# A change to a kernel

A Trainium2 kernel in Tile. Each change is traced through the code before it is run; then its result is given, and at the end why.

## The inputs

From the reference program:

~~~python
D_MODEL = 1024
BATCH = 1
SEQ = 256
DEPTH = 2
GRID_W = 64
CTX_LEN = 256
NORM_EPS = 1e-6
ROPE_THETA = 10000.0
Q_BLOCK = 128
GDN_HEADS = 8
GDN_DK = 64
GDN_DV = 64
GDN_CONV = 5
GDN_CHUNK = 64
GDN_QK_W = GDN_HEADS * GDN_DK
GDN_V_W = GDN_HEADS * GDN_DV
MLA_HEADS = 8
MLA_NOPE = 64
MLA_ROPE = 32
MLA_V = 64
MLA_Q_LORA = 256
MLA_KV_LORA = 128
NA_HEADS = 8
NA_DIM = 64
NA_WIN_H = 8
NA_WIN_W = 16
NA_W = NA_HEADS * NA_DIM
GQA_HEADS = 8
GQA_KV_HEADS = 2
GQA_DIM = 64
D_FF = -(-(8 * D_MODEL) // (3 * 256)) * 256
EVEN_SPLITS = (2 * GDN_QK_W + GDN_V_W, GDN_V_W, 2 * GDN_HEADS, 2 * GDN_HEADS, MLA_Q_LORA, MLA_KV_LORA, MLA_ROPE)
ODD_SPLITS = (NA_W, NA_W, NA_W, GQA_HEADS * GQA_DIM, GQA_KV_HEADS * GQA_DIM, GQA_KV_HEADS * GQA_DIM)
IN_EVEN = sum(EVEN_SPLITS)
IN_ODD = sum(ODD_SPLITS)
MIX_EVEN = GDN_V_W + MLA_HEADS * MLA_V
MIX_ODD = NA_W + GQA_HEADS * GQA_DIM
N_EVEN = (DEPTH + 1) // 2
N_ODD = DEPTH // 2
HEAD_DIM = 64
ATTN_WIDTH = D_MODEL // 2
KV_HEADS = 2
def setup_inputs(seed=0):
    out = dict(first_inputs(seed))
    for name, value in second_inputs(seed + 1).items():
        if name != "x":
            out[name + "_2"] = value
    return out
def setup_inputs(seed=0):
    import zlib
    import numpy as np
    out = dict(_drawn_inputs(seed))
    spreads = {}
    factors = {'mla_q_norm': 4.703,
     'mla_kv_norm': 2.98,
     'na_rpb': 12.351,
     'gqa_q_norm': 4.458,
     'gqa_k_norm': 4.477,
     'conv_ln_b_2': 4.665,
     'gdn_out_norm': 2.921}
    for name, (base, spread) in spreads.items():
        noise = np.random.default_rng([zlib.crc32(name.encode()), seed]).standard_normal(out[name].shape)
        drawn = base * np.exp(spread * noise) if base else spread * noise
        out[name] = jnp.asarray(drawn.astype(out[name].dtype))
    for name, factor in factors.items():
        out[name] = (out[name] * factor).astype(out[name].dtype)
    return out
~~~

## The kernel

This version passes the check below. Parts that the changes do not touch are left out, as marked.

~~~python
import math
from contextlib import ExitStack
import numpy as np
import concourse.bass as bass
import concourse.tile as tile
from concourse import mybir
from concourse._compat import with_exitstack
F32 = mybir.dt.float32
FR = mybir.dt.float32r
BF = mybir.dt.bfloat16
I32 = mybir.dt.int32
AF = mybir.ActivationFunctionType
ALU = mybir.AluOpType
AX = mybir.AxisListType
PSUM = bass.MemoryType.PSUM
DRAM = bass.MemoryType.DRAM
D = 1024
S = 256
EPS = 1e-6
NEG = -1.0e30
def _consts():
    packs = {}
    def put(pack, name, a):
        a = np.asarray(a, np.float32).reshape(128, -1)
        packs.setdefault(pack, []).append((name, a))
# ... lines 26 to 43 left out
    def axial(rot):
        t = np.arange(S)
        n = rot // 4
        inv = (10000.0 ** (-(np.arange(n, dtype=np.float32)) / np.float32(n))).astype(np.float32)
        row = (t // 64).astype(np.float32)
        col = (t % 64).astype(np.float32)
        ang = np.concatenate([row[:, None] * inv, col[:, None] * inv], -1).astype(np.float32)
        cs, sn = np.cos(ang.astype(np.float64)), np.sin(ang.astype(np.float64))
        full = np.concatenate([cs, cs, -sn, sn], -1)
        return full.reshape(2, 128, 2 * rot).transpose(1, 0, 2)
# ... lines 54 to 79 left out
CONST, COFF = _consts()
class Ctx:
    pass
def load_const(K, pack, pool):
    t = sbt(K, [128, CONST[pack].shape[1]], F32, "const_" + pack, 1, pool)
    K.nc.gpsimd.dma_start(t, K.ins["const_" + pack])
    K.cst[pack] = t
def const(K, n):
    pack, a, b = COFF[n]
    return K.cst[pack][:, a:b]
def setup(K, tc, ctx, ins, out):
    K.nc = tc.nc
    K.tc = tc
    K.ins = ins
    K.out = out
    K.n = 0
    K.sb = ctx.enter_context(tc.tile_pool(name="sb", bufs=1))
    K.cur = K.sb
    K.dr = ctx.enter_context(tc.tile_pool(name="dr", bufs=1, space=DRAM))
    K.cst = {}
    K.open = []
    K.np = 2
    K.c = lambda n: const(K, n)
def nm(K, s="t"):
    K.n += 1
    return f"{s}{K.n}"
def sbt(K, shape, dt=F32, tag=None, bufs=1, pool=None):
    return (pool or K.sb).tile(shape, dt, name=nm(K, tag or "u"), tag=tag or nm(K, "one"), bufs=bufs)
def cut(K, shape, dt=F32, tag=None, bufs=1):
    return sbt(K, shape, dt, tag, bufs, K.cur)
class Pool:
    def __init__(self, K, name, side="left"):
        self.K, self.name, self.side = K, name, side
    def __enter__(self):
        K = self.K
        self.cm = K.tc.tile_pool(name=nm(K, self.name), bufs=1, reuse_waits="tile", side=self.side)
        p = self.cm.__enter__()
        self.old = K.cur
        K.cur = p
        return p
    def __exit__(self, *a):
        self.K.cur = self.old
        return self.cm.__exit__(*a)
def opened(K, name, side="left"):
    cm = K.tc.tile_pool(name=nm(K, name), bufs=1, reuse_waits="tile", side=side)
    p = cm.__enter__()
    K.open.append((p, cm))
    return p
def closed(K, p):
    for q, cm in K.open:
        if q is p:
            cm.__exit__(None, None, None)
class On:
    def __init__(self, K, pool):
        self.K, self.pool = K, pool
    def __enter__(self):
        self.old, self.K.cur = self.K.cur, self.pool
    def __exit__(self, *a):
        self.K.cur = self.old
class Banks:
    def __init__(self, K, kinds, alias=()):
        self.K, self.kinds, self.alias = K, kinds, dict(alias)
    def __enter__(self):
        K = self.K
        self.cm = K.tc.tile_pool(name=nm(K, "ps"), bufs=1, space=PSUM, reuse_waits="tile")
        K.ps = self.cm.__enter__()
        K.kinds, K.alias = self.kinds, self.alias
    def __exit__(self, *a):
        return self.cm.__exit__(*a)
def bank(K, kind):
    kind = K.alias.get(kind, kind)
    return K.ps.tile([128, 512], F32, name=nm(K, kind), tag=kind, bufs=K.kinds[kind])
def acc(K):
    return bank(K, "acc")
def aux(K):
    return bank(K, "aux")
KG = 2
class Weights:
    def __init__(self, K, pool, rb, hb, tag=""):
        self.K, self.tag = K, tag
        self.raws, self.parts, self.nr = [], [], 0
        self.pool = pool
        self.turn("V")
        self.add(pool, rb, hb)
    def turn(self, pattern, then=None):
        self.first = pattern if then else ""
        self.rest = then or pattern
        self.nt = 0
    def engine(self):
        n, self.nt = self.nt, self.nt + 1
        c = self.first[n] if n < len(self.first) else self.rest[(n - len(self.first)) % len(self.rest)]
        return self.K.nc.gpsimd if c == "P" else self.K.nc.vector
    def add(self, pool, rb, hb):
        self.raws.append((pool, rb))
        self.parts.append((pool, hb))
        self.order()
    def drop(self):
        self.raws.pop()
        self.parts.pop()
        self.order()
    def order(self):
        def spread(xs):
            at = [((i + 0.5) / n, j) for j, (_, n) in enumerate(xs) for i in range(n)]
            return [xs[j] for _, j in sorted(at)]
        self.ro, self.po = spread(self.raws), spread(self.parts)
    def tiles(self):
        K = self.K
        rp, rn = self.ro[self.nr % len(self.ro)]
        pp, pn = self.po[self.nr % len(self.po)]
        self.nr += 1
        return (sbt(K, [128, KG, 512], F32, "wraw", rn, rp), sbt(K, [128, KG, 512], FR, "whi" + self.tag, pn, pp),
                sbt(K, [128, KG, 512], FR, "wlo" + self.tag, pn, pp))
    def cut(self, raw, hi, lo, eng):
        self.K.nc.scalar.copy(hi, raw)
        (eng or self.engine()).tensor_tensor(lo, raw, hi.bitcast(F32), op=ALU.subtract)
    def load(self, w, kt0, nk, c0, wd, eng=None):
        raw, hi, lo = self.tiles()
        self.K.nc.sync.dma_start(raw[:, :nk, :wd],
                                 w[kt0 * 128:(kt0 + nk) * 128, c0:c0 + wd].rearrange("(k p) n -> p k n", p=128))
        self.cut(raw[:, :nk, :wd], hi[:, :nk, :wd], lo[:, :nk, :wd], eng)
        return hi, lo
    def load2(self, wa, wb, kt0, c0):
        raw, hi, lo = self.tiles()
        for i, w in enumerate((wa, wb)):
            self.K.nc.sync.dma_start(raw[:, :, i * 256:(i + 1) * 256],
                                     w[kt0 * 128:(kt0 + KG) * 128, c0:c0 + 256].rearrange("(k p) n -> p k n", p=128))
        self.cut(raw, hi, lo, None)
        return hi, lo
def split(K, hi, lo, src, hi_eng=None):
    nc = K.nc
    (hi_eng or nc.scalar.copy)(hi, src)
    nc.vector.tensor_tensor(lo, src, hi.bitcast(F32), op=ALU.subtract)
def newton(K, v, post=1.0, tag=""):
# ... lines 213 to 228 left out
def rsqrt(K, ss, scale, eps, post=1.0, tag=""):
    p, n = ss.shape[0], ss.shape[-1]
    v = sbt(K, [128, 1 if n == 1 else 64], F32, "rsv%d" % (n == 1) + tag, 2)[:, :n][:p]
    K.nc.vector.tensor_scalar(v, ss, float(scale), float(eps), op0=ALU.mult, op1=ALU.add)
    return newton(K, v, post, tag)
def rstd2(K, ss, tag=""):
    v = sbt(K, [128, 1], F32, "rsv1" + tag, 2)
    K.nc.vector.tensor_scalar(v, ss[:, 0:1], ss[:, 1:2], D * EPS, op0=ALU.add, op1=ALU.add)
    return newton(K, v, math.sqrt(D), tag)
def mod_begin(K):
# ... lines 239 to 251 left out
    K.grow = [[K.dr.tile([2, D], F32, name=f"grow{l}{i}") for i in range(2)] for l in range(2)]
    K.modc = [sbt(K, [128, 2, 48]) for l in range(2)]
def mod_chunk(K, W, pool, l, n, both=False, rows=1):
    nc = K.nc
    ps = bank(K, "gv")
    row = sbt(K, [5, 512], F32, "mrow", rows, pool)
    nc.gpsimd.dma_start(row[4:5, :], K.ins["b_mod"][l, n * 512:(n + 1) * 512].unsqueeze(0))
    for g in range(0, 8, KG):
        hi, lo = W.load(K.ins["w_mod"][l], g, KG, n * 512, 512, nc.gpsimd if both and g % 4 else None)
        for k in range(KG):
            kt = g + k
            nc.tensor.matmul(ps[:4, :], K.cl[:, kt, :], hi[:, k, :], start=(kt == 0), stop=False)
            nc.tensor.matmul(ps[:4, :], K.cl[:, kt, :], lo[:, k, :], start=False, stop=(kt == 7))
    nc.scalar.copy(row[:4, :], ps[:4, :])
    sec, half = divmod(n, 2)
    sel = K.c("sel")[:5, :]
    ps = bank(K, "gv")
    if sec in (2, 5):
        i = sec // 3
        g = sbt(K, [2, 512], F32, "mgr", 1, pool)
        nc.gpsimd.dma_start(g, K.ins["g_post"][l, i, half * 512:half * 512 + 512].partition_broadcast(2))
        nc.tensor.matmul(ps[:2, :], sel, row, start=True, stop=True)
        nc.vector.tensor_tensor(g, ps[:2, :], g, op=ALU.mult)
        nc.gpsimd.dma_start(K.grow[l][i][:, half * 512:half * 512 + 512], g)
        return
    for f in range(4):
        nc.tensor.matmul(ps[:, 2 * f:2 * f + 2], row[:, f * 128:(f + 1) * 128], sel, start=True, stop=True)
    f0 = sec * 8 + half * 4
    dst = K.modc[l][:, :, f0:f0 + 4]
    src = ps[:, :8].rearrange("p (f s) -> p s f", s=2)
    if sec in (1, 4):
        gain = K.col("pre")[:, (l * 2 + sec // 3) * 8 + half * 4:(l * 2 + sec // 3) * 8 + half * 4 + 4]
        nc.vector.scalar_tensor_tensor(dst, src, 1.0, bc(gain, [128, 2, 4], 1), op0=ALU.add, op1=ALU.mult)
    else:
        nc.vector.tensor_copy(dst, src)
def gate_row(K, l, s, i):
    t = cut(K, [128, D])
    K.nc.gpsimd.dma_start(t, K.grow[l][i][s].partition_broadcast(128))
    return t
def coef_mod(K, l, i, s):
    m = K.modc[l]
    sh, sc = 24 * i, 24 * i + 8
    return lambda k: (m[:, s, sc + k:sc + k + 1], m[:, s, sh + k:sh + k + 1])
def rstd_of(K, h, junk, scale=1.0 / D, eps=EPS):
    nc = K.nc
    ss = sbt(K, [128, 1], F32, "ss", 8)
    nc.scalar.activation(junk, h, AF.Square, accum_out=ss)
    return rsqrt(K, ss, scale, eps)
# ... lines 300 to 314 left out
def norm_tile(K, h, ss, coef, hi, lo, t, row=None):
    r = rstd2(K, ss, "n")
    x = cut(K, [128, D], F32, "xn", 2)
    for q in range(2):
        cs = slice(q * 512, q * 512 + 512)
        if row is not None:
            K.nc.vector.scalar_tensor_tensor(x[:, cs], h[:, cs], r, row[:, cs], op0=ALU.mult, op1=ALU.mult)
        else:
            K.nc.vector.tensor_scalar_mul(x[:, cs], h[:, cs], r)
    to_features(K, x, coef, hi, lo, t)
def squares(K, h, ss, q, tag="yj"):
    j = cut(K, [128, 512], F32, tag, 1)
    K.nc.scalar.activation(j, h[:, q * 512:q * 512 + 512], AF.Square, accum_out=ss[:, q:q + 1])
def post_norm(K, G, hdst, after, sq=True, T=2):
# ... lines 329 to 350 left out
def mm3(K, ps, ah, al, bh, bl, start, stop):
    mm = K.nc.tensor.matmul
    mm(ps, ah, bh, start=start, stop=False)
    mm(ps, ah, bl, start=False, stop=False)
    mm(ps, al, bh, start=False, stop=stop)
def kts(xh, xl, n=None):
    return [(xh[:, k, :], xl[:, k, :]) for k in range(n or xh.shape[1])]
def by_chunk(nc_, T):
    return [(c, t) for c in range(nc_) for t in range(T)]
def by_tile(nc_, T):
    return [(c, t) for t in range(T) for c in range(nc_)]
def linear_tok(K, W, xs, w, chunks, order, consume, kord=None):
    KT = len(xs)
# ... lines 364 to 380 left out
def linear_feat(K, W, xh, xl, w, KT, c0, fts, T, consume, order=None):
# ... lines 382 to 393 left out
def linear_deep(K, W, src, w, KT, lags, consume):
    G = range(0, KT, KG)
# ... lines 396 to 419 left out
def feat_split(K, hi, lo, ps, scale=1.0):
    if scale == 1.0:
        return split(K, hi, lo, ps)
    K.nc.scalar.mul(hi, ps, float(scale))
    K.nc.vector.scalar_tensor_tensor(lo, ps, float(scale), hi.bitcast(F32), op0=ALU.mult, op1=ALU.subtract)
def heads_T(K, src, hi, lo, T, scale=1.0, ps=None):
    ps = aux(K) if ps is None else ps
    for t in range(T):
        K.nc.tensor.transpose(ps[:, t * 128:(t + 1) * 128], src(t), K.ident)
    feat_split(K, hi, lo, ps[:, :T * 128], scale)
def attend(K, pair, t, score, v, O, kinds=("s", "s", "tp", "tp")):
# ... lines 431 to 461 left out
def out_features(K, O, hi, lo, k0, t):
    n = O.shape[-1] // 128
    ps = aux(K)
    for k in range(n):
        K.nc.tensor.transpose(ps[:, k * 128:(k + 1) * 128], O[:, k * 128:(k + 1) * 128], K.ident)
    tk = slice(t * 128, (t + 1) * 128)
    split(K, hi[:, k0:k0 + n, tk], lo[:, k0:k0 + n, tk], ps[:, :n * 128].rearrange("p (k t) -> p k t", k=n))
def bc(ap, shape, axis):
    return ap.unsqueeze(axis).to_broadcast(shape)
def l0_inproj_small(K, W):
    ws = [W.load(K.ins["w_in_even"], g, KG, 2048, 448) for g in range(0, 8, KG)]
    pss = [bank(K, k) for k in ("g", "g", "g", "po")]
    for kt in range(8):
        wh, wl = ws[kt // KG]
        for t in range(4):
            tk = slice(t * 128, (t + 1) * 128)
            mm3(K, pss[t][:, :448], K.uh[:, kt, tk], K.ul[:, kt, tk], wh[:, kt % KG, :448], wl[:, kt % KG, :448],
                kt == 0, kt == 7)
    for t in range(4):
        K.nc.scalar.copy(K.small[:, t, :], pss[t][:, :448])
def l0_first_norm(K, mods):
    nc = K.nc
    X = cut(K, [128, 4, D], F32)
# ... lines 485 to 511 left out
def l0_mla(K, O):
# ... lines 513 to 552 left out
    WK, WQ = Weights(K, K.cur, 1, 1, "k"), Weights(K, K.cur, 1, 1, "q")
# ... lines 554 to 583 left out
            def score(h, t, ps):
                q1, q2, k1, k2 = heads[h]
                tk = slice(t * 128, (t + 1) * 128)
                mm3(K, ps[:, :n], q1[:, tk], q2[:, tk], k1[:, :n], k2[:, :n], True, True)
                return ps[:, :n], None
# ... lines 589 to 613 left out
def gdn_gate(K, W):
    nc = K.nc
    def consume(ci, t, ps):
        g = cut(K, [128, 512], F32, "cvs", 2)
        e = cut(K, [128, 8, 64], F32, "cvo", 2)
        ef = e.rearrange("p h v -> p (h v)")
        nc.scalar.mul(g, ps, 0.5)
        nc.scalar.activation(ef, g, AF.Tanh)
        nc.vector.scalar_tensor_tensor(ef, ef, 1.0, g, op0=ALU.add, op1=ALU.mult)
        nc.gpsimd.tensor_tensor(e, e, bc(K.row("out_norm"), [128, 8, 64], 1), op=ALU.mult)
        nc.gpsimd.dma_start(K.gated[t], ef)
    linear_tok(K, W, kts(K.uh, K.ul), K.ins["w_in_even"], [(1536, 512)], [(0, t) for t in range(4)], consume)
def gdn_norm(K, i):
    nc = K.nc
    ss = cut(K, [128, 32], F32, "nss", 1)
    x = K.qkv[i]
    for t in range(4):
        sq = cut(K, [128, 512], F32, "gsq", 1)
        nc.scalar.activation(sq, x[:, t, :], AF.Square)
        nc.vector.tensor_reduce(ss[:, t * 8:(t + 1) * 8], sq.rearrange("p (h d) -> p h d", h=8), axis=AX.X, op=ALU.add)
    r = rsqrt(K, ss, 1.0, EPS, 1.0 if i else 0.125)
    for t in (1, 0, 3, 2):
        xv = x[:, t, :].rearrange("p (h d) -> p h d", h=8)
        (nc.vector if t % 2 else nc.gpsimd).tensor_tensor(xv, xv, bc(r[:, t * 8:(t + 1) * 8], [128, 8, 64], 2), op=ALU.mult)
# ... lines 638 to 661 left out
    K.g, K.beta = g, beta
    K.eg, K.ekd, K.glc = [], [], []
# ... lines 664 to 683 left out
def gdn_decay(K, t, d, bufs):
    nc = K.nc
    sx = "fb"[d]
    R = cut(K, [128, 8, 64], F32, "gR", 2)
# ... lines 688 to 691 left out
    nc.tensor.matmul(ps, K.identb, bc(K.negb[d], [128, 8, 64], 1), start=False, stop=True)
    E = cut(K, [128, 8, 64], F32, "gE", bufs)
# ... lines 694 to 696 left out
def gdn_matrices(K, second):
    nc = K.nc
    E = {}
# ... lines 700 to 730 left out
def gdn_invert(K, X, tmps):
    nc = K.nc
    L = cut(K, [128, 2, 1024], F32, "gL")
    X = X.rearrange("p (d x) c -> p d (x c)", d=2)
    l0 = cut(K, [128, 1024], F32, "b4", 2)
    nc.gpsimd.memset(X, 0.0)
    for d in range(2):
        nc.gpsimd.memset(X[:, d, 0:1024:33], 1.0)
        scr = K.dr.tile([4, 32, 32, 32], F32, name=f"scr{d}")
# ... lines 740 to 755 left out
    for d in (1, 0):
        P = K.P[d]
        scr = K.dr.tile([4, 32, 32, 32], F32, name=f"scx{d}")
# ... lines 759 to 764 left out
        XT = cut(K, [128, 4, 8, 32], F32, "b4", 2)
        Y = cut(K, [128, 4, 8, 32], F32, "b4", 2)
# ... lines 767 to 797 left out
def gdn_operands(K, d, t):
    nc = K.nc
    q, k, v = K.qkv
    P = K.P[d]
# ... lines 802 to 806 left out
    nc.vector.tensor_tensor(ke, tv(k), sc(K.eg[d]), op=ALU.mult)
    nc.vector.tensor_tensor(qe, tv(q), sc(K.eg[d]), op=ALU.mult)
# ... lines 809 to 826 left out
    Q = cut(K, [128, 8, 64], F32, "gQ", 2)
    nc.sync.dma_start(Q, K.Qd[d, t].rearrange("p (h c) -> p h c", h=8))
    return u, wq, kd, Q
def gdn_o(K, t, a, o, ps):
    if (t, a) in K.owritten:
        K.nc.vector.tensor_tensor(K.O[o, t, :], K.O[o, t, :], ps[o], op=ALU.add)
    else:
        K.owritten.add((t, a))
        K.nc.scalar.copy(K.O[o, t, :], ps[o])
# ... lines 836 to 866 left out
def gdn_run(K):
    K.owritten = set()
    for i in range(4):
        for d in range(2):
            t = i if d == 0 else (1, 0, 3, 2)[i]
            ops = gdn_operands(K, d, t)
            for a in ((0, 1) if d == 0 else (1, 0)):
                gdn_state(K, d, i == 0 and a == d, t, a, *ops, K.S[d])
def gdn_post(K):
    nc = K.nc
    for s in range(2):
        ss = cut(K, [128, 16], F32, "goss", 2)
        gts = []
        for t in (2 * s, 2 * s + 1):
            gt = cut(K, [128, 512], F32, "ggt", 2)
            nc.gpsimd.dma_start(gt[:64], K.gated[t][64:])
            nc.gpsimd.dma_start(gt[64:], K.gated[t][:64])
            gts.append(gt)
            sq = cut(K, [128, 512], F32, "gosq", 1)
            nc.scalar.activation(sq, K.O[:, t, :], AF.Square)
            nc.vector.tensor_reduce(ss[:, t % 2 * 8:t % 2 * 8 + 8], sq.rearrange("p (h d) -> p h d", h=8), axis=AX.X,
                                    op=ALU.add)
        r = rsqrt(K, ss, 1.0 / 64, EPS)
        for t in (2 * s, 2 * s + 1):
            ov = K.O[:, t, :].rearrange("p (h d) -> p h d", h=8)
            nc.vector.tensor_tensor(ov, ov, bc(r[:, t % 2 * 8:t % 2 * 8 + 8], [128, 8, 64], 2), op=ALU.mult)
            nc.gpsimd.tensor_tensor(K.O[:, t, :], K.O[:, t, :], gts[t % 2], op=ALU.mult)
def gdn_out(K, gh, gl):
    for t in range(4):
        tp = aux(K)
        for p in range(4):
            K.nc.tensor.transpose(tp[:, p * 128:(p + 1) * 128], K.O[:, t, p * 128:(p + 1) * 128], K.c("swap"))
        tk = slice(t * 128, (t + 1) * 128)
        split(K, gh[:, :, tk], gl[:, :, tk], tp.rearrange("p (q t) -> p q t", q=4))
def ffn_feat(K, W, l, T, hT, between):
    nc = K.nc
    wg, wu = K.ins["w_ffn_gate"][l], K.ins["w_ffn_up"][l]
    for f0 in range(0, 22, 2):
        ps4 = [acc(K) for _ in range(4)]
        def mms(cs, g, wh, wl, js):
            for j in js:
                fs = slice(j % 2 * 256 + j // 2 * 128, j % 2 * 256 + j // 2 * 128 + 128)
                for k in range(KG):
                    mm3(K, ps4[j][:, cs], wh[:, k, fs], wl[:, k, fs], K.uh[:, g + k, cs], K.ul[:, g + k, cs],
                        g + k == 0, g + k == 7)
        if f0 == 0:
            ws = [(g, *W.load2(wg, wu, g, f0 * 128)) for g in range(0, 8, KG)]
            for cs in (slice(0, T // 2), slice(T // 2, T)):
                for j in range(4):
                    for w in ws:
                        mms(cs, *w, [j])
        else:
            for g in range(0, 8, KG):
                mms(slice(0, T), g, *W.load2(wg, wu, g, f0 * 128), range(4))
        for f in range(2):
            s = cut(K, [128, 512], F32, "sg", 2)
            nc.scalar.activation(s[:, :T], ps4[2 * f][:, :T], AF.Silu)
            nc.vector.tensor_tensor(hT[:, f0 + f, :T], ps4[2 * f + 1][:, :T], s[:, :T], op=ALU.mult)
        between(f0 // 2)
def ffn_tok(K, W, T, xs, ws, nf, act, mh, ml):
# ... lines 927 to 931 left out
            def mms(t, g, wh, wl):
                tk = slice(t * 128, (t + 1) * 128)
                for k in range(KG):
                    mm3(K, pt[t][:, :wd], xs[g + k][0][:, tk], xs[g + k][1][:, tk], wh[:, k, :wd], wl[:, k, :wd],
                        g + k == 0, g + k == 7)
# ... lines 937 to 952 left out
def per_head_norm(K, x, H, g):
    nc = K.nc
    sq = cut(K, [128, 8, 64], F32, "phs", 1)
    ss = cut(K, [128, 8], F32, "phn", 2)
    nc.scalar.activation(sq[:, :H], x, AF.Square)
    nc.vector.tensor_reduce(ss[:, :H], sq[:, :H], axis=AX.X, op=ALU.add)
    r = rsqrt(K, ss[:, :H], 1.0 / 64, EPS)
    nc.vector.tensor_tensor(x, x, bc(r, [128, H, 64], 2), op=ALU.mult)
    nc.gpsimd.tensor_tensor(x, x, bc(g, [128, H, 64], 1), op=ALU.mult)
def rope_tok(K, x, H, n, cc, ns, eng, tag):
    hf = n // 2
    a = cut(K, [128, H, n], F32, tag + "a", 1)
    b = cut(K, [128, H, n], F32, tag + "b", 1)
    eng.tensor_tensor(a, x[:, :, :n], bc(cc, [128, H, n], 1), op=ALU.mult)
    eng.tensor_tensor(b[:, :, :hf], x[:, :, hf:n], bc(ns[:, :hf], [128, H, hf], 1), op=ALU.mult)
    eng.tensor_tensor(b[:, :, hf:], x[:, :, :hf], bc(ns[:, hf:], [128, H, hf], 1), op=ALU.mult)
    eng.tensor_tensor(x[:, :, :n], a, b, op=ALU.add)
def pairs_T(K, x, n, hi, lo, tk, scale=1.0):
    ps = aux(K)
    for p in range(n):
        K.nc.tensor.transpose(ps[:, p * 128:(p + 1) * 128], x[:, p * 128:(p + 1) * 128], K.ident)
    feat_split(K, hi[:, :n, tk], lo[:, :n, tk], ps[:, :n * 128].rearrange("p (q t) -> p q t", q=n), scale)
def score_of(K, qh, ql, kh, kl, n, r, tk, ps):
    mm3(K, ps[:, :n], qh[r, tk], ql[r, tk], kh[r, :n], kl[r, :n], True, True)
    return ps[:, :n]
def l1_mixer(K, W, oh, ol):
# ... lines 979 to 987 left out
    def tok(t):
        return slice(t * 128, (t + 1) * 128)
# ... lines 990 to 1016 left out
    O = [cut(K, [128, 1024]) for _ in range(2)]
    def na(t):
        for pair in range(4):
            def score(h, t, ps):
                b = cut(K, [128, 256], F32, "nab", 4)
                nc.gpsimd.dma_start(b, K.ins["rpbx"][h, t * 128:(t + 1) * 128, :])
                r = slice((h % 2) * 64, (h % 2) * 64 + 64)
                ps = score_of(K, qh[:, pair], ql[:, pair], kh[:, pair], kl[:, pair], 512, r, tok(t), ps)
                nc.vector.tensor_tensor(ps[:, 256:], ps[:, 256:], b, op=ALU.add)
                return ps, None
            attend(K, pair, t, score, lambda h, j: vn[:, j, h * 64:h * 64 + 64], O[t][:, pair * 128:(pair + 1) * 128])
    def gqa(t):
        for pair in range(4):
            g = pair // 2
            def score(h, t, ps):
                r = slice((h % 2) * 64, (h % 2) * 64 + 64)
                return score_of(K, gqh[:, pair], gql[:, pair], gkh[:, g], gkl[:, g], 512, r, tok(t), ps), None
            attend(K, pair, t, score, lambda h, j: vg[:, j, g * 64:g * 64 + 64],
                   O[t][:, 512 + pair * 128:640 + pair * 128])
    linear_tok(K, W, xs, w, chunks, [(c, t) for c in (1, 2) for t in range(4)] + [(0, 2), (0, 3)],
               consume)
    na(0)
    linear_tok(K, W, xs, w, chunks, [(4, t) for t in range(4)] + [(3, 2), (3, 3)], consume)
    na(1)
    for n in range(9, 10):
        mod_chunk(K, W, K.cur, 1, n, True)
    for t in range(2):
        gqa(t)
# ... lines 1045 to 1055 left out
    K.rc, K.rs = cut(K, [128, 2, 16]), cut(K, [128, 2, 16])
# ... lines 1057 to 1078 left out
def s_conv(K, i, oh, ol):
# ... lines 1080 to 1094 left out
    def pool(c, ps):
        u = up[:, c, :]
        nc.scalar.copy(u[:, 16:], ps[:, :256])
        s = [cut(K, [128, 272], F32, "pls", 2) for _ in range(2)]
        cur, step = u, 1
        for lev in range(2 if c == 0 else 4):
            nxt = s[lev % 2]
            last = lev == (1 if c == 0 else 3)
            r = slice(64, 128) if last else slice(0, 128)
            lo = 2 * step - 1
            nc.gpsimd.tensor_tensor(nxt[r, lo:], cur[r, lo:], cur[r, lo - step:272 - step], op=ALU.add)
            prev, cur, step = cur, nxt, 2 * step
        x = px[:, c, :]
        ic = K.c("invcnt").rearrange("p (c t) -> p c t", c=2)[:, c, :]
        nc.gpsimd.tensor_tensor(x[:64], prev[:64, 16:], ic[:64], op=ALU.mult)
        nc.gpsimd.tensor_tensor(x[64:], cur[64:, 16:], ic[64:], op=ALU.mult)
        nc.gpsimd.tensor_tensor(x, x, u[:, 16:], op=ALU.subtract)
    def pool_out(c):
        po = aux(K)
        for q in range(2):
            r = slice(q * 64, q * 64 + 64)
            nc.tensor.matmul(po[r, :256], gw[r, c, :], px[r, c, :], start=True, stop=True)
        y = cut(K, [128, 256], F32, "ply", 1)
        nc.vector.tensor_scalar_mul(y, po[:, :256], psc[:, i, c:c + 1])
        split(K, oh[:, 6 + c, :], ol[:, 6 + c, :], y)
    def conv(c):
        o = cv[:, c, :]
        if c == 1:
            nc.gpsimd.tensor_scalar(o, yp[:, c, 0:256], dw[:, i, c, 0:1], dwb[:, i, c:c + 1], op0=ALU.mult, op1=ALU.add)
            for j in range(1, 31):
                m = cut(K, [128, 256], F32, "cvm", 2)
                nc.gpsimd.tensor_scalar(m, yp[:, c, j:j + 256], dw[:, i, c, j:j + 1], None, op0=ALU.mult)
                nc.gpsimd.tensor_tensor(o, o, m, op=ALU.add)
            return
        nc.vector.tensor_scalar(o, yp[:, c, 0:256], dw[:, i, c, 0:1], dwb[:, i, c:c + 1], op0=ALU.mult, op1=ALU.add)
        for j in range(1, 31):
            nc.vector.scalar_tensor_tensor(o, yp[:, c, j:j + 256], dw[:, i, c, j:j + 1], o, op0=ALU.mult, op1=ALU.add)
# ... lines 1132 to 1158 left out
    def consume(f, ps):
        if f < 2:
            nc.scalar.mul(a[:, f, :], ps[:, :256], 0.5)
        elif f < 4:
            th = cut(K, [128, 256], F32, "cth", 2)
            nc.scalar.activation(th, ps[:, :256], AF.Tanh, scale=0.5)
            nc.vector.scalar_tensor_tensor(yp[:, f - 2, 30:], th, 1.0, a[:, f - 2, :], op0=ALU.add, op1=ALU.mult)
        else:
            pool(f - 4, ps)
# ... lines 1168 to 1204 left out
def s_topk(K, t, idx, mask):
    nc = K.nc
    n = 128 * (t + 1)
    ca = K.c("causal").rearrange("p (t s) -> p t s", t=2)[:, t, :n]
    wk = idx[t][:, :n]
    nc.vector.tensor_tensor(wk, wk, ca, op=ALU.add)
    m8 = cut(K, [128, 8], F32, "m8", 2)
    for _ in range(8):
        nc.vector.max(m8, wk)
        nc.vector.match_replace(wk, m8, wk, -3.0e38)
    nc.vector.tensor_scalar(wk, wk, -2.0e38, NEG, op0=ALU.is_gt, op1=ALU.mult)
    nc.vector.tensor_tensor(mask[:, :n], wk, ca, op=ALU.add)
def s_attend(K, g, t, qh, ql, kh, kl, mask, U, O):
    nc = K.nc
    n = 128 * (t + 1)
    tk = slice(t * 128, t * 128 + 128)
    v = U[:, :, 640 + g * 64:704 + g * 64]
    Og = O[:, g * 256:g * 256 + 256].rearrange("p (x h d) -> p h x d", x=2, h=2)
    for hh in range(2):
        r = slice(hh * 64, hh * 64 + 64)
        ps = bank(K, "s")
        for x in range(2):
            cs = slice(x * n, x * n + n)
            nc.tensor.matmul(ps[:, cs], K.identb, mask[:, :n], start=True, stop=False)
            mm3(K, ps[:, cs], qh[r, 2 * g + x, tk], ql[r, 2 * g + x, tk], kh[r, g, :n], kl[r, g, :n], False, True)
        nmx, sm = cut(K, [128, 2], F32, "anx", 4), cut(K, [128, 2], F32, "asm", 4)
        nc.vector.tensor_reduce(nmx, ps[:, :2 * n].rearrange("p (x s) -> p x s", x=2), axis=AX.X, op=ALU.max, negate=True)
        p, pt = cut(K, [128, 512], F32, "p", 3), cut(K, [128, 512], F32, "pt", 3)
        tp = bank(K, "tp")
        for x in range(2):
            cs = slice(x * n, x * n + n)
            nc.scalar.activation(p[:, cs], ps[:, cs], AF.Exp, bias=nmx[:, x:x + 1], accum_out=sm[:, x:x + 1])
        for j in range(2 * (t + 1)):
            nc.tensor.transpose(tp[:, j * 128:(j + 1) * 128], p[:, j * 128:(j + 1) * 128], K.ident)
        (nc.vector.tensor_copy if hh else nc.scalar.copy)(pt[:, :2 * n], tp[:, :2 * n])
        po = bank(K, "po")
        for x in range(2):
            for j in range(t + 1):
                nc.tensor.matmul(po[:, x * 64:x * 64 + 64], pt[:, x * n + j * 128:x * n + j * 128 + 128], v[:, j, :],
                                 start=(j == 0), stop=(j == t))
        rs = cut(K, [128, 2], F32, "rs", 4)
        nc.vector.reciprocal(rs, sm)
        nc.vector.tensor_tensor(Og[:, hh], po[:, :128].rearrange("p (x d) -> p x d", x=2), bc(rs, [128, 2, 64], 2),
                                op=ALU.mult)
def s_mixer(K, W, i, xh, xl, oh, ol):
    nc = K.nc
    w = K.ins["w_in_2"][i]
    U = cut(K, [128, 2, 1872])
    idx = [cut(K, [128, 256]) for _ in range(2)]
    mask = [cut(K, [128, 256], BF) for _ in range(2)]
    chunks = [(1360, 512), (848, 512), (336, 512), (0, 336)]
    def consume(ci, t, ps):
        c0, wd = chunks[ci]
        nc.scalar.copy(U[:, t, c0:c0 + wd], ps[:, :wd])
    xs = kts(xh, xl)
    cons, conv, pool_out, finish = s_conv(K, i, oh, ol)
    linear_feat(K, W, xh, xl, w, 8, 1872, list(range(4)), 256, cons, [1, 3, 0, 2])
    linear_tok(K, W, xs, w, chunks, by_chunk(4, 2), consume)
    kh, kl = cut(K, [128, 2, 256], FR), cut(K, [128, 2, 256], FR)
    qh, ql = cut(K, [128, 4, 256], FR), cut(K, [128, 4, 256], FR)
    kds = []
    for t in range(2):
        x = U[:, t, 0:640].rearrange("p (h d) -> p h d", d=64)
        rope_tok(K, x, 10, 16, K.rc[:, t, :], K.rs[:, t, :], nc.vector, "rq")
        kds.append(cut(K, [128, 2, 2, 64], F32, "akd", 2))
        nc.vector.tensor_copy(kds[t], bc(U[:, t, 512:640].rearrange("p (h d) -> p h d", d=64), [128, 2, 2, 64], 2))
    with Pool(K, "ix"):
        s_index(K, U, idx, mask)
    for t, kd in enumerate(kds):
        tk = slice(t * 128, t * 128 + 128)
        pairs_T(K, kd.rearrange("p g x d -> p (g x d)"), 2, kh, kl, tk)
        pairs_T(K, U[:, t, 0:512], 4, qh, ql, tk, 0.125)
    linear_feat(K, W, xh, xl, w, 8, 1872, [4, 5], 256, cons)
    conv(1)
    conv(0)
    finish()
    with Pool(K, "at"):
        O = [cut(K, [128, 512]) for _ in range(2)]
        def att(t):
            for g in range(2):
                s_attend(K, g, t, qh, ql, kh, kl, mask[t], U, O[t])
            out_features(K, O[t], oh, ol, 0, t)
        att(0)
        for c in range(2):
            pool_out(c)
        att(1)
def ple_product(K, W, i, pp):
    nc = K.nc
    ph, pl = cut(K, [128, 2, 256], FR), cut(K, [128, 2, 256], FR)
    pt = cut(K, [128, 2, 256])
    nc.gpsimd.dma_start(pt, K.ins["p_2"][i, 0].rearrange("(t p) f -> p t f", p=128))
    for t in range(2):
        pairs_T(K, pt[:, t, :], 2, ph, pl, slice(t * 128, t * 128 + 128))
    def consume(c, t, ps):
        nc.scalar.copy(pp[:, t, c * 512:c * 512 + 512], ps)
    return lambda: linear_tok(K, W, kts(ph, pl), K.ins["ple_proj_2"][i], [(0, 512), (512, 512)], by_chunk(2, 2), consume)
def ple(K, W, i, xh, xl, pp, h, after=None, out=None):
    nc = K.nc
    sss = {}
    def consume(c, t, ps):
        cs = slice(c * 512, c * 512 + 512)
        e = cut(K, [128, 512], F32, "ple", 2)
        nc.scalar.activation(e, ps, AF.Tanh, scale=0.5)
        nc.vector.scalar_tensor_tensor(e, e, 1.0, pp[:, t, cs], op0=ALU.add, op1=ALU.mult)
        nc.vector.scalar_tensor_tensor(h[t][:, cs], e, 0.5, h[t][:, cs], op0=ALU.mult, op1=ALU.add)
        if out is not None:
            nc.sync.dma_start(out[0, t * 128:(t + 1) * 128, cs], h[t][:, cs])
        else:
            if t not in sss:
                sss[t] = cut(K, [128, 2], F32, "yss", 4)
            squares(K, h[t], sss[t], c)
            if c == 1:
                return lambda: after(t, sss[t])
    linear_tok(K, W, kts(xh, xl), K.ins["ple_gate_2"][i], [(0, 512), (512, 512)], by_chunk(2, 2), consume)
@with_exitstack
def body(ctx, tc, ins, out, dbg=None, stop=None):
    K = Ctx()
    setup(K, tc, ctx, ins, out)
    K.dbg = (lambda n, ap: dbg(K, n, ap)) if dbg else (lambda n, ap: None)
    nc = K.nc
    mod_begin(K)
    cols = sbt(K, [128, ins["cols"].shape[1]])
    nc.scalar.dma_start(cols, ins["cols"])
    K.col = lambda n: cols[:, _COLS[n][0]:_COLS[n][1]]
    load_const(K, "id", K.sb)
    K.ident = K.c("ident")
    rows = sbt(K, [128, ins["rows"].shape[1]])
    nc.gpsimd.dma_start(rows, ins["rows"][0].partition_broadcast(128))
    K.row = lambda n: rows[:, _ROWS[n][0]:_ROWS[n][1]]
    K.Qd = {(d, t): K.dr.tile([128, 512], F32, name=f"Qd{d}{t}") for d in range(2) for t in range(4)}
    K.gated = [K.dr.tile([128, 512], F32, name=f"gated{t}") for t in range(4)]
    h = layer0(K)
    layer1(K, h)
    for t in range(2):
        K.dbg(f"h1_{t}", h[t])
    second(K, h)
def l0_mixer(K, W, Om):
    nc = K.nc
    with Pool(K, "c0") as c0:
        K.ones = cut(K, [128, 64])
        nc.gpsimd.memset(K.ones, 1.0)
        K.S = [cut(K, [128, 4, 128]) for _ in range(2)]
        with Pool(K, "qkv"):
            K.small = cut(K, [128, 4, 448])
            K.qkv = [cut(K, [128, 4, 512]) for _ in range(3)]
            with Pool(K, "pq") as pP:
                K.P = [cut(K, [128, 4, 8, 64]) for _ in range(2)]
                pX = opened(K, "X", "right")
                K.uh, K.ul = sbt(K, [128, 8, 512], FR, pool=pX), sbt(K, [128, 8, 512], FR, pool=pX)
                W.add(pX, 1, 2)
                with Pool(K, "n0", "right") as p0:
                    W.add(p0, 4, 1)
                    W.turn("V")
                    def mods():
                        for n in range(4):
                            mod_chunk(K, W, K.cur, 0, n, rows=3)
                        load_const(K, "gdn", pX)
                        load_const(K, "l0", c0)
                    l0_first_norm(K, mods)
                    W.drop()
                    W.turn("V")
                K.identb = sbt(K, [128, 128], BF, pool=pX)
                nc.gpsimd.tensor_copy(K.identb, K.ident)
                K.negb = []
                for n in ("neg_f", "neg_b"):
                    t = sbt(K, [128, 64], BF, pool=pX)
                    nc.gpsimd.tensor_copy(t, K.c(n))
                    K.negb.append(t)
                with Pool(K, "gin", "right") as pg:
                    K.xcs = []
                    for i in range(2):
                        x = cut(K, [128, 2, 260])
                        nc.gpsimd.memset(x[:, :, 0:2], 0.0)
                        nc.gpsimd.memset(x[:, :, 258:260], 0.0)
                        K.xcs.append(x)
                    l0_inproj_small(K, W)
                    with On(K, pP):
                        gdn_gates(K)
                    with Pool(K, "gq") as pq:
                        with On(K, pg):
                            gdn_conv(K, W, 4, 4, True)
                        with Pool(K, "g1"):
                            gdn_norm(K, 1)
                            gdn_matrices(K, False)
                        with On(K, pg):
                            gdn_conv(K, W, 0, 4, True)
                        gdn_norm(K, 0)
                        gdn_matrices(K, True)
                        with Pool(K, "g2"):
                            gdn_invert(K, Om, K.S)
                        with On(K, pg):
                            W.turn("P")
                            gdn_conv(K, W, 8, 4, False)
                            gdn_gate(K, W)
                            W.turn("V")
                W.drop()
                closed(K, pX)
                K.po = opened(K, "o", "right")
                K.O = sbt(K, [128, 4, 512], pool=K.po)
                with Pool(K, "g3"):
                    for d in range(2):
                        nc.gpsimd.memset(K.S[d], 0.0)
                    gdn_run(K)
                    gdn_post(K)
                    with Pool(K, "mla", "right"):
                        l0_mla(K, Om)
                        for n in range(4, 12):
                            mod_chunk(K, W, K.po, 0, n, True)
def layer0(K):
    nc = K.nc
    ins = K.ins
    K.W = W = Weights(K, opened(K, "w", "right"), 2, 2)
    pmo = opened(K, "mo", "right")
    Om = sbt(K, [128, 4, 512], pool=pmo)
    with Banks(K, {"g": 3, "s": 2, "tp": 1, "po": 1, "gv": 1}, {"acc": "s", "aux": "g"}):
        l0_mixer(K, W, Om)
    K.ph = opened(K, "h")
    h = [sbt(K, [128, D], pool=K.ph) for _ in range(2)]
    K.px5 = opened(K, "x5")
    K.uh, K.ul = sbt(K, [128, 8, 512], FR, pool=K.px5), sbt(K, [128, 8, 512], FR, pool=K.px5)
    K.phc = opened(K, "hc")
    hc = [sbt(K, [128, D], pool=K.phc) for _ in range(2)]
    hh = hc + h
    for nme, hs in (("ctx", hc), ("x", h)):
        for t in range(2):
            nc.gpsimd.dma_start(hs[t], ins[nme][0, t * 128:(t + 1) * 128, :])
    st = lambda t: 1 if t < 2 else 0
    with Banks(K, {"acc": 5, "aux": 2, "gv": 1}):
        with Pool(K, "tmp"):
            mh, ml = cut(K, [128, 8, 512], FR), cut(K, [128, 8, 512], FR)
            gdn_out(K, mh[:, 0:4], ml[:, 0:4])
            for t in range(4):
                out_features(K, Om[:, t, :], mh, ml, 4, t)
            K.dbg("gh", mh[:, 0:4])
            K.dbg("mh", mh[:, 4:8])
            closed(K, K.po)
            closed(K, pmo)
            K.px = opened(K, "w", "right")
            W.add(K.px, 1, 2)
            G = [gate_row(K, 0, s, 0) for s in range(2)]
            linear_tok(K, W, kts(mh, ml), ins["w_out_even"], [(0, 512), (512, 512)], by_chunk(2, 4),
                       post_norm(K, lambda t: G[st(t)], lambda t: hh[t],
                                 lambda t, ss: norm_tile(K, hh[t], ss, coef_mod(K, 0, 1, st(t)), K.uh, K.ul, t), T=4),
                       )
            for t in range(4):
                K.dbg(f"hm0_{t}", hh[t])
        with Pool(K, "ff"):
            hT = cut(K, [128, 22, 512])
            W.turn("PPPP", "V")
            with Pool(K, "sg"):
                ffn_feat(K, W, 0, 512, hT, lambda i: mod_chunk(K, W, K.cur, 1, i) if i < 8 else None)
            with Pool(K, "ffd"):
                G = [gate_row(K, 0, s, 1) for s in range(2)]
                def src(g, nk):
                    xh, xl = cut(K, [128, KG, 512], FR, "dxh", 3), cut(K, [128, KG, 512], FR, "dxl", 3)
                    split(K, xh[:, :nk], xl[:, :nk], hT[:, g:g + nk, :])
                    return xh, xl
                linear_deep(K, W, src, ins["w_ffn_down"][0], 22, [0, 1, 1, 2],
                            post_norm(K, lambda t: G[st(t)], lambda t: hh[t],
                                      lambda t, ss: norm_tile(K, hh[t], ss, coef_mod(K, 1, 0, st(t)), K.uh, K.ul, t), T=4))
                for n in range(8, 9):
                    mod_chunk(K, W, K.cur, 1, n, True)
        for t in range(4):
            K.dbg(f"h0_{t}", hh[t])
    closed(K, K.phc)
    closed(K, K.px)
    W.drop()
    return h
def silu_mul(K):
    def act(m, pg, pu):
        K.nc.scalar.activation(m, pg, AF.Silu)
        K.nc.vector.tensor_tensor(m, pu, m, op=ALU.mult)
    return act
def relu_square(K):
    def act(m, p):
        K.nc.scalar.activation(m, p, AF.Relu)
        K.nc.vector.tensor_tensor(m, m, m, op=ALU.mult)
    return act
def mix_banks(K):
    return Banks(K, {"acc": 2, "aux": 1, "s": 2, "tp": 2, "po": 1}, {"gv": "aux"})
def ffn_banks(K):
    return Banks(K, {"acc": 5, "aux": 3}, {"gv": "aux"})
def layer1(K, h):
    nc = K.nc
    ins = K.ins
    W = K.W
    K.px = opened(K, "w", "right")
    W.add(K.px, 1, 2)
    with Pool(K, "l1o"):
        load_const(K, "rest", K.cur)
        oh, ol = cut(K, [128, 8, 256], FR), cut(K, [128, 8, 256], FR)
        W.turn("PPPPPP", "V")
        with mix_banks(K), Pool(K, "l1"):
            l1_mixer(K, W, oh, ol)
        bk = ffn_banks(K)
        bk.__enter__()
        K.dbg("oh", oh)
        closed(K, K.px)
        W.drop()
        pa = opened(K, "a", "right")
        K.uh, K.ul = sbt(K, [128, 8, 256], FR, pool=pa), sbt(K, [128, 8, 256], FR, pool=pa)
        K.pa = pa
        K.px = opened(K, "w", "right")
        W.add(K.px, 2, 6)
        with Pool(K, "tmp"):
            G = gate_row(K, 1, 0, 0)
            linear_tok(K, W, kts(oh, ol), ins["w_out_odd"][0], [(0, 512), (512, 512)], by_tile(2, 2),
                       post_norm(K, lambda t: G, lambda t: h[t],
                                 lambda t, ss: norm_tile(K, h[t], ss, coef_mod(K, 1, 1, 0), K.uh, K.ul, t)))
            for n in range(10, 12):
                mod_chunk(K, W, K.cur, 1, n, True)
    closed(K, K.px5)
    K.ppp = opened(K, "pp")
    K.pp = sbt(K, [128, 2, D], pool=K.ppp)
    for t in range(2):
        K.dbg(f"hm1_{t}", h[t])
    with Pool(K, "ff"):
        mh, ml = cut(K, [128, 22, 256], FR), cut(K, [128, 22, 256], FR)
        W.turn("PPPPPPPP", "VVP")
        with Pool(K, "sg"):
            ffn_tok(K, W, 2, kts(K.uh, K.ul), (ins["w_ffn_gate"][1], ins["w_ffn_up"][1]), 2816,
                    silu_mul(K), mh, ml)
        with Pool(K, "tmp"):
            G = gate_row(K, 1, 0, 1)
            R = row_tile(K, ins["norm_mix_pre_2"][0])
            product = ple_product(K, W, 0, K.pp)
            rope2_tables(K, K.ppp)
            linear_deep(K, W, lambda g, nk: (mh[:, g:g + nk], ml[:, g:g + nk]), ins["w_ffn_down"][1], 22, [0, 5],
                        post_norm(K, lambda t: G, lambda t: h[t],
                                  lambda t, ss: norm_tile(K, h[t], ss, None, K.uh, K.ul, t, R)))
            W.turn("P")
            product()
    bk.__exit__(None, None, None)
def row_tile(K, ap):
    t = cut(K, [128, D])
    K.nc.gpsimd.dma_start(t, ap.partition_broadcast(128))
    return t
def second(K, h):
    nc = K.nc
    ins = K.ins
    W = K.W
    xh, xl = K.uh, K.ul
    ctx = ExitStack()
    p2 = ctx.enter_context(Pool(K, "s"))
    load_const(K, "rest", p2)
    K.identb = cut(K, [128, 128], BF)
    nc.gpsimd.tensor_copy(K.identb, K.ident)
    pp = K.pp
    for i in range(2):
        with Pool(K, "so"):
            oh, ol = cut(K, [128, 8, 256], FR), cut(K, [128, 8, 256], FR)
            closed(K, K.px)
            W.drop()
            K.px = opened(K, "w", "right")
            W.add(K.px, 1, 2)
            W.turn("PPPP", "V")
            with mix_banks(K), Pool(K, "sU"):
                s_mixer(K, W, i, xh, xl, oh, ol)
            closed(K, K.px)
            W.drop()
            K.px = opened(K, "w", "right")
            W.add(K.px, 2, 6)
            bk = ffn_banks(K)
            bk.__enter__()
            K.dbg(f"so{i}", oh)
            with Pool(K, "tmp"):
                G = row_tile(K, ins["norm_mix_post_2"][i])
                R = row_tile(K, ins["norm_mlp_pre_2"][i])
                linear_tok(K, W, kts(oh, ol), ins["w_out_2"][i], [(0, 512), (512, 512)], by_tile(2, 2),
                           post_norm(K, lambda t: G, lambda t: h[t],
                                     lambda t, ss: norm_tile(K, h[t], ss, None, xh, xl, t, R)),
                           [4, 5, 6, 7, 0, 1, 2, 3])
        for t in range(2):
            K.dbg(f"shm{i}_{t}", h[t])
        with Pool(K, "ff"):
            mh, ml = cut(K, [128, 32, 256], FR), cut(K, [128, 32, 256], FR)
            W.turn("PPPPPPPP", "VVP")
            with Pool(K, "sg"):
                ffn_tok(K, W, 2, kts(xh, xl), (ins["w_up_2"][i],), 4096, relu_square(K), mh, ml)
            with Pool(K, "tmp"):
                G = row_tile(K, ins["norm_mlp_post_2"][i])
                linear_deep(K, W, lambda g, nk: (mh[:, g:g + nk], ml[:, g:g + nk]), ins["w_down_2"][i], 32, [0, 5],
                            post_norm(K, lambda t: G, lambda t: h[t],
                                      lambda t, ss: to_features(K, h[t], None, xh, xl, t), sq=False))
        for t in range(2):
            K.dbg(f"shf{i}_{t}", h[t])
        with Pool(K, "tmp"):
            if i == 0:
                R = row_tile(K, ins["norm_mix_pre_2"][1])
                product = ple_product(K, W, 1, pp)
                ple(K, W, i, xh, xl, pp, h,
                    lambda t, ss: norm_tile(K, h[t], ss, None, xh, xl, t, R))
                W.turn("P")
                product()
            else:
                ple(K, W, i, xh, xl, pp, h, out=K.out)
        bk.__exit__(None, None, None)
        for t in range(2):
            K.dbg(f"s{i}_{t}", h[t])
    ctx.close()
    closed(K, K.px)
    closed(K, K.pa)
    closed(K, K.W.pool)
    closed(K, K.ppp)
    closed(K, K.ph)
_DIRECT = ["x", "ctx", "w_mod", "b_mod", "w_ffn_gate", "w_ffn_up", "w_ffn_down", "w_in_odd", "w_out_odd",
           "p_2", "positions_2", "w_in_2", "conv_pw_2", "pool_w_2", "w_out_2", "w_up_2", "w_down_2",
           "ple_proj_2", "ple_gate_2", "norm_mix_post_2", "norm_mlp_post_2", "norm_mix_pre_2", "norm_mlp_pre_2"]
_SQUEEZE = ["w_in_even", "w_out_even"]
def _cols(v):
    v = np.asarray(v)
    return np.moveaxis(v.reshape(v.shape[:-1] + (-1, 128)), -1, 0)
def _na_index():
    q = np.arange(S)
    qr, qc = q[:, None] // 64, q[:, None] % 64
    kr, kc = q[None, :] // 64, q[None, :] % 64
    start = np.clip(qc - 8, 0, 64 - 16)
    inside = (kc >= start) & (kc < start + 16)
    at = (kr - qr + 7) * 31 + (kc - qc + 15)
    return np.where(inside, at, 15 * 31)
def _arrays(i):
    i = {k: np.asarray(v) for k, v in i.items()}
    a = {}
    for n in _DIRECT:
        a[n] = i[n]
    for n in _SQUEEZE:
        a[n] = i[n][0]
    for n, v in CONST.items():
        a["const_" + n] = v
    a["ccols"] = np.stack([_cols(i["c"][0]), _cols(i["c_ctx"])], -1)
    a["g_post"] = np.stack([i["g_post_mix"], i["g_post_ffn"]], 1)
    wq = i["mla_w_q_up"][0].reshape(256, 8, 96)
    a["w_q"] = np.concatenate([wq, wq[:, :, 80:96], wq[:, :, 64:80]], -1).reshape(256, 1024)
    wkv = i["mla_w_kv_up"][0].reshape(128, 8, 2, 64)
    a["w_kv"] = wkv.transpose(2, 0, 1, 3).reshape(256, 512)
    cols = {
        "mla_qn": _cols(i["mla_q_norm"][0]), "mla_kvn": _cols(i["mla_kv_norm"][0]),
        "conv": np.moveaxis(_cols(i["gdn_conv"][0]), 1, 2),
        "pre": _cols(np.stack([i["g_pre_mix"], i["g_pre_ffn"]], 1)),
        "dw": np.moveaxis(_cols(i["conv_dw_2"]), 2, 3), "dwb": _cols(i["conv_b_2"]),
        "lng": _cols(i["conv_ln_g_2"]), "lnb": _cols(i["conv_ln_b_2"]), "psc": _cols(i["pool_scale_2"]),
    }
    a["cols"] = np.concatenate([v.reshape(128, -1) for v in cols.values()], 1)
    a["rows"] = np.concatenate([i[n].reshape(-1) for n in
                                ("gdn_a_log", "gdn_dt_bias", "gdn_out_norm", "gqa_q_norm", "gqa_k_norm")])[None]
    rpb = np.concatenate([i["na_rpb"][0].reshape(8, -1), np.full((8, 1), NEG, np.float32)], 1)
    a["rpbx"] = np.take(rpb, _na_index(), axis=1)
    out = {}
    for n, v in a.items():
        v = np.ascontiguousarray(v)
        out[n] = v.astype(np.int64) if v.dtype.kind in "iu" else v
    return out
_ROWS = {"a_log": (0, 16), "dt_bias": (16, 32), "out_norm": (32, 96), "gqa_qn": (96, 160), "gqa_kn": (160, 224)}
_COLS = {}
# ... lines 1659 to 1663 left out
def kernel(**inputs):
# ... lines 1665 to 1668 left out
    for name, a in _arrays(inputs).items():
        arrays[f"in_{name}_dram"] = a
        ins[name] = nc.dram_tensor(f"in_{name}_dram", a.shape, mybir.dt.from_np(a.dtype), kind="ExternalInput").ap()
    out = nc.dram_tensor("out_0_dram", (1, S, D), F32, kind="ExternalOutput").ap()
# ... lines 1673 to 1677 left out
~~~

## The check

Each version is built for the chip and then run in the instruction-level simulator with its race detector on. The run must end, and the outputs must be finite and agree with the reference within bounds. A version can fail by a data race, a semaphore race, a deadlock, NaN or inf, wrong values, a read of memory that it has not written, or a refusal by the build. The simulator fills memory that was never written with NaN and refuses most reads of bytes that still belong to an earlier tile. Tile gives a tile its slot at its first write; tiles of one tag take their slots in the order in which the code first writes them, while other ready work may be reordered; a deadlock over slots is found when the kernel is built.

## Change 1, to the kernel above

~~~diff
--- before.py
+++ after.py
@@ -1408,7 +1408,7 @@
                     gdn_post(K)
                     with Pool(K, "mla", "right"):
                         l0_mla(K, Om)
-                        for n in range(4, 12):
+                        for n in range(4, 8):
                             mod_chunk(K, W, K.po, 0, n, True)
 def layer0(K):
     nc = K.nc
~~~

### Trace

1. The diff has one hunk. In `l0_mixer`, inside `with Pool(K, "mla", "right")`, the loop `for n in range(4, 12)` around `mod_chunk(K, W, K.po, 0, n, True)` becomes `range(4, 8)`. Layer 0 chunks 8, 9, 10 and 11 are no longer issued there. The buffers involved are `K.modc[0]` (`[128, 2, 48]`, SBUF), the DRAM tiles `K.grow[0][i]` (`[2, D]`), bank kind "gv", tags "mrow" and "mgr" in `K.po`, and the "wraw", "whi" and "wlo" turns.

2. What does each chunk write? `sec, half = divmod(n, 2)`. For n=4, sec=2, half=0: `i = sec // 3` is 0 and `K.grow[0][0][:, 0:512]` is written. For n=5, columns 512 to 1023 of the same tile. For n=6, sec=3: `f0 = 24`, so `K.modc[0][:, :, 24:28]`. For n=7, `28:32`. For n=8, sec=4, half=0: `f0 = 32`, `modc[0][:, :, 32:36]`, through the `sec in (1, 4)` branch. For n=9, `36:40`. For n=10, sec=5: `i = 1`, `K.grow[0][1][:, 0:512]`; n=11 its other half.

3. Are chunks 8 to 11 of layer 0 issued elsewhere? The printed calls are: `mod_chunk(K, W, K.cur, 0, n, rows=3)` with n in 0..3; the changed loop; `mod_chunk(K, W, K.cur, 1, i) if i < 8` in `ffn_feat`'s `between`; `mod_chunk(K, W, K.cur, 1, n, True)` with n=8 in layer 0, n=9 in `l1_mixer` and n in 10..11 in `layer1`. All calls after the changed one carry l=1. With l=1 the targets are `K.modc[1]` and `K.grow[1]`, which are separate tiles by the list comprehensions in `mod_begin`. Layer 1 therefore has a full 0..11, and layer 0 now has only 0..7 from printed lines. Lines of `l0_mla`, `mod_begin` and others are left out; the original loop already covered 4..11, so together with 0..3 it made exactly twelve chunks.

4. Who reads `modc[0]` columns 32 to 39? After `w_out_even`, `norm_tile(K, hh[t], ss, coef_mod(K, 0, 1, st(t)), K.uh, K.ul, t)`. In `coef_mod` with i=1: `sh, sc = 24 * i, 24 * i + 8`, thus sh=24 and sc=32. The returned lambda gives `m[:, s, sc + k:sc + k + 1]`, so k=0 reads column 32, k=3 reads 35, k=7 reads 39, for s=1 (t=0,1) and s=0 (t=2,3). The shift reads 24 to 31, which n=6 and n=7 still write. The scale columns 32 to 39 have no printed writer.

5. Could an earlier write cover those bytes? `K.modc = [sbt(K, [128, 2, 48]) for l in range(2)]` allocates with a unique "one" tag in `K.sb`, and the printed lines show no memset of it. Chunks 0 to 3 write sec 0 and 1, columns 0 to 15. The tile has its slot from those first writes, so no slot wait is left hanging; columns 32 to 39 are simply bytes never written. The simulator fills those with NaN.

6. Who reads `K.grow[0][1]`? `G = [gate_row(K, 0, s, 1) for s in range(2)]` in pool "ffd" does `dma_start(t, K.grow[l][i][s].partition_broadcast(128))`. With l=0, i=1 the whole `[2, D]` DRAM tile now has no printed writer. That is a read of a tile with no first write. Could the builder object earlier than the run? How Tile treats a read of a tile never written is not on the printed lines.

7. Does dropping the four chunks break any turn or wait? `Weights.tiles` advances `nr` by 16 fewer trips (four `load` calls per chunk); the modulus picks the pool, and each `load` writes hi and lo before its matmuls. `turn("PPPP", "V")` later resets `nt`. "gv" still gets two `bank` calls per remaining chunk, each written by a matmul with `start=True`. The row tiles in `K.po` keep their tags. Nothing that remains needs the removed instructions except the readers of the lost data. This place closes.

8. Which is met first? On run order, the scale read in `to_features` (body left out, its coefficient operands fixed by `coef_mod`) precedes the "ffd" gate read. In the first, SBUF bytes never written feed the normalised features; in the second, a DRAM tile never written feeds the post-norm gate. If the first read passed unchecked, NaN would spread; the second is a read of a whole tile without a writer.

9. Forecast: failure is certain on every schedule from the printed lines. The rank is first unwritten memory read (columns 32 to 39 of `modc[0]`, and all of `K.grow[0][1]`), with NaN in `K.uh` as the alternative label.

Verdict before the run: it reads memory that it has not written, or goes out of bounds (chance of passing: 2 in 100).

### Result

The version read memory that it had not written, or went out of bounds.

~~~text
RuntimeError: Attempt to read data for sbuf tensor u9_74 (id: 10) accessed memory that's uninitialized
~~~

## Why change 1 failed

Another version passed the same check. Against the failing version:

~~~diff
--- before.py
+++ after.py
@@ -1408,7 +1408,7 @@
                     gdn_post(K)
                     with Pool(K, "mla", "right"):
                         l0_mla(K, Om)
-                        for n in range(4, 8):
+                        for n in range(4, 10):
                             mod_chunk(K, W, K.po, 0, n, True)
 def layer0(K):
     nc = K.nc
@@ -1452,7 +1452,7 @@
             hT = cut(K, [128, 22, 512])
             W.turn("PPPP", "V")
             with Pool(K, "sg"):
-                ffn_feat(K, W, 0, 512, hT, lambda i: mod_chunk(K, W, K.cur, 1, i) if i < 8 else None)
+                ffn_feat(K, W, 0, 512, hT, lambda i: mod_chunk(K, W, K.cur, i < 8, i if i < 8 else i + 2) if i < 10 else None)
             with Pool(K, "ffd"):
                 G = [gate_row(K, 0, s, 1) for s in range(2)]
                 def src(g, nk):
~~~

The cause lies in the code. Layer 0 modulation chunks 8 to 11 were issued only by the loop in `l0_mixer`; `range(4, 8)` drops them, and every later printed `mod_chunk` call passes layer 1. For n=8 and n=9, sec is 4 and `f0` is 32 and 36, so `K.modc[0][:, :, 32:40]` has no writer. `coef_mod(K, 0, 1, st(t))` takes its scale from column `sc = 24 * i + 8`, that is 32 to 39. The message names `u9_74`, an untagged SBUF tile with a low number, so one made early. The exact count passes through left-out lines, but `K.modc[0]` is the only SBUF tile that outlives the dropped chunks and loses a writer by the change.

The first repair hunk, `range(4, 10)`, writes those columns. Chunks 10 and 11 write `K.grow[0][1]`, which `gate_row(K, 0, s, 1)` reads. The second hunk issues them at `i` 8 and 9 of `ffn_feat`'s eleven trips, where `i < 8` is False and so passes layer 0, and `i + 2` gives 10 and 11, before pool "ffd" reads the rows. Both hunks restore the missing work, so they cure rather than silence.

The rule, from the check, is that a version can fail by a read of memory that it has not written. A chip would be harmed too (not run): it would scale features by whatever bytes lay there.

The trace in hindsight. The forecast was right. Steps 2 to 5 decided it: the writers of each chunk were listed, and the reader of columns 32 to 39 was matched to none. The message shows that an SBUF read is the one refused, which agrees with the order in step 8. The run was reached with the read of `K.grow[0][1]` in the program, so the builder did not refuse it, which answers step 6; whether the simulator would refuse that read stays open. That second fault is real by the printed code (not run separately), and the passing version removes it with the `between` lambda. Step 8 rested on the left-out body of `to_features`, and steps 3 and 5 on `mod_begin` holding no other writer.

To carry over. When a change shortens a loop whose iterations fill different slices of shared tiles, map each dropped index to the slice it wrote and look for another writer before that slice's first reader.
